# Rebalancing the output-projection work between the second attention half and the closing phase

A Trainium2 kernel in Tile, reviewed for correctness before it was run.

## The reference

~~~python
import math
import jax, jax.numpy as jnp
from jax import lax
import numpy as np
D_MODEL = 1024
BATCH = 1
SEQ = 2048
DEPTH = 1
D_MIX = 2 * D_MODEL
ATTN_WIDTH = D_MIX // 2
V_HEAD_DIM = 128
QK_HEAD_DIM = V_HEAD_DIM // 2
ATTN_HEADS = ATTN_WIDTH // V_HEAD_DIM
Q_WIDTH = ATTN_HEADS * 2 * QK_HEAD_DIM
K_WIDTH = ATTN_HEADS * 2 * QK_HEAD_DIM
V_WIDTH = ATTN_HEADS * V_HEAD_DIM
LRU_WIDTH = D_MIX - ATTN_WIDTH
LRU_BLOCKS = 8
LRU_BLOCK = LRU_WIDTH // LRU_BLOCKS
LRU_C = 8.0
CONV_WIDTH = 4
Q_BLOCK = 128
NORM_EPS = 1e-6
IN_SPLITS = (Q_WIDTH, K_WIDTH, V_WIDTH, ATTN_WIDTH, LRU_WIDTH, LRU_WIDTH)
D_IN_PROJ = sum(IN_SPLITS)
SPLIT_POINTS = tuple(int(v) for v in np.cumsum(IN_SPLITS)[:-1])
kernel_name = "hymba_diffattn_rglru_sandwich"
def rmsnorm(x, g):
    xf = x.astype(jnp.float32)
    y = xf * lax.rsqrt(jnp.mean(xf * xf, axis=-1, keepdims=True) + NORM_EPS)
    return (y * g.astype(jnp.float32)).astype(x.dtype)
def lambda_init_for(layer_idx):
    return 0.8 - 0.6 * math.exp(-0.3 * layer_idx)
def diff_attention(q, k, v, lam):
    S = q.shape[1]
    scale = QK_HEAD_DIM ** -0.5
    outs = []
    for i in range(S // Q_BLOCK):
        q0 = i * Q_BLOCK
        end = q0 + Q_BLOCK
        s = jnp.einsum('bqhcd,bkhcd->bhcqk', q[:, q0:end], k[:, :end],
                       preferred_element_type=jnp.float32) * scale
        qpos = q0 + jnp.arange(Q_BLOCK)
        kpos = jnp.arange(end)
        causal = kpos[None, :] <= qpos[:, None]
        p = jax.nn.softmax(jnp.where(causal, s, -jnp.inf), axis=-1)
        w = p[:, :, 0] - lam * p[:, :, 1]
        outs.append(jnp.einsum('bhqk,bkhe->bqhe', w, v[:, :end].astype(jnp.float32)))
    return jnp.concatenate(outs, axis=1)
def causal_depthwise_conv(x, w, b):
    y = lax.conv_general_dilated(
        x, w[:, None, :].astype(x.dtype), window_strides=(1,), padding=[(CONV_WIDTH - 1, 0)],
        dimension_numbers=('NWC', 'WIO', 'NWC'), feature_group_count=x.shape[-1])
    return y + b.astype(x.dtype)
def _lin_combine(c1, c2):
    a1, b1 = c1
    a2, b2 = c2
    return a1 * a2, a2 * b1 + b2
def rg_lru(xc, w_r, b_r, w_i, b_i, lam_param):
    B, S, _ = xc.shape
    xb = xc.reshape(B, S, LRU_BLOCKS, LRU_BLOCK).astype(jnp.float32)
    r = jax.nn.sigmoid(jnp.einsum('bsnc,ncd->bsnd', xb, w_r.astype(jnp.float32)).reshape(B, S, LRU_WIDTH)
                       + b_r.astype(jnp.float32))
    gi = jax.nn.sigmoid(jnp.einsum('bsnc,ncd->bsnd', xb, w_i.astype(jnp.float32)).reshape(B, S, LRU_WIDTH)
                        + b_i.astype(jnp.float32))
    log_a = -LRU_C * r * jax.nn.softplus(-lam_param.astype(jnp.float32))
    a = jnp.exp(log_a)
    mult = jnp.sqrt(jnp.maximum(-jnp.expm1(2.0 * log_a), 0.0))
    bterm = mult * gi * xc.astype(jnp.float32)
    _, h = lax.associative_scan(_lin_combine, (a, bterm), axis=1)
    return h
def setup_inputs(seed: int = 0) -> dict:
    key = jax.random.key(seed)
    ks = jax.random.split(key, 20)
    f32 = jnp.float32
    x = jax.random.normal(ks[0], (BATCH, SEQ, D_MODEL), f32)
    pre_norm_g = 1.0 + 0.05 * jax.random.normal(ks[1], (DEPTH, D_MODEL), f32)
    w_in = jax.random.normal(ks[2], (DEPTH, D_MODEL, D_IN_PROJ), f32) * D_MODEL ** -0.5
    lambda_q1 = 0.1 * jax.random.normal(ks[3], (DEPTH, QK_HEAD_DIM), f32)
    lambda_k1 = 0.1 * jax.random.normal(ks[4], (DEPTH, QK_HEAD_DIM), f32)
    lambda_q2 = 0.1 * jax.random.normal(ks[5], (DEPTH, QK_HEAD_DIM), f32)
    lambda_k2 = 0.1 * jax.random.normal(ks[6], (DEPTH, QK_HEAD_DIM), f32)
    subln_g = 1.0 + 0.05 * jax.random.normal(ks[7], (DEPTH, V_HEAD_DIM), f32)
    conv_w = jax.random.normal(ks[8], (DEPTH, CONV_WIDTH, LRU_WIDTH), f32) * CONV_WIDTH ** -0.5
    conv_b = 0.02 * jax.random.normal(ks[9], (DEPTH, LRU_WIDTH), f32)
    w_rgate = jax.random.normal(ks[10], (DEPTH, LRU_BLOCKS, LRU_BLOCK, LRU_BLOCK), f32) * LRU_BLOCK ** -0.5
    b_rgate = 0.02 * jax.random.normal(ks[11], (DEPTH, LRU_WIDTH), f32)
    w_igate = jax.random.normal(ks[12], (DEPTH, LRU_BLOCKS, LRU_BLOCK, LRU_BLOCK), f32) * LRU_BLOCK ** -0.5
    b_igate = 0.02 * jax.random.normal(ks[13], (DEPTH, LRU_WIDTH), f32)
    a0 = jax.random.uniform(ks[14], (DEPTH, LRU_WIDTH), f32, 0.9, 0.999)
    s0 = a0 ** (1.0 / LRU_C)
    lru_lambda = jnp.log(s0) - jnp.log1p(-s0)
    w_out = jax.random.normal(ks[15], (DEPTH, D_MIX, D_MODEL), f32) * D_MIX ** -0.5
    post_norm_g = 1.0 + 0.05 * jax.random.normal(ks[16], (DEPTH, D_MODEL), f32)
    return {"x": x, "pre_norm_g": pre_norm_g, "w_in": w_in,
            "lambda_q1": lambda_q1, "lambda_k1": lambda_k1,
            "lambda_q2": lambda_q2, "lambda_k2": lambda_k2, "subln_g": subln_g,
            "conv_w": conv_w, "conv_b": conv_b,
            "w_rgate": w_rgate, "b_rgate": b_rgate, "w_igate": w_igate, "b_igate": b_igate,
            "lru_lambda": lru_lambda, "w_out": w_out, "post_norm_g": post_norm_g}
def reference(x, pre_norm_g, w_in, lambda_q1, lambda_k1, lambda_q2, lambda_k2, subln_g,
              conv_w, conv_b, w_rgate, b_rgate, w_igate, b_igate, lru_lambda, w_out, post_norm_g):
    B, S, _ = x.shape
    for l in range(DEPTH):
        h = rmsnorm(x, pre_norm_g[l])
        proj = jnp.einsum('bsd,de->bse', h, w_in[l])
        q, k, v, g_attn, x_lru, g_lru = jnp.split(proj, SPLIT_POINTS, axis=-1)
        lam_init = lambda_init_for(l)
        lam = (jnp.exp(jnp.sum(lambda_q1[l].astype(jnp.float32) * lambda_k1[l].astype(jnp.float32)))
               - jnp.exp(jnp.sum(lambda_q2[l].astype(jnp.float32) * lambda_k2[l].astype(jnp.float32)))
               + lam_init)
        qh = q.reshape(B, S, ATTN_HEADS, 2, QK_HEAD_DIM)
        kh = k.reshape(B, S, ATTN_HEADS, 2, QK_HEAD_DIM)
        vh = v.reshape(B, S, ATTN_HEADS, V_HEAD_DIM)
        o = diff_attention(qh, kh, vh, lam)
        o = rmsnorm(o, subln_g[l]) * (1.0 - lam_init)
        y_attn = o.reshape(B, S, ATTN_WIDTH).astype(x.dtype) * jax.nn.silu(g_attn)
        xc = causal_depthwise_conv(x_lru, conv_w[l], conv_b[l])
        hr = rg_lru(xc, w_rgate[l], b_rgate[l], w_igate[l], b_igate[l], lru_lambda[l])
        y_lru = hr.astype(x.dtype) * jax.nn.silu(g_lru)
        y = jnp.concatenate([y_attn, y_lru], axis=-1)
        y = jnp.einsum('bse,ed->bsd', y, w_out[l])
        x = x + rmsnorm(y, post_norm_g[l])
    return x
_drawn_inputs = setup_inputs
def setup_inputs(seed=0):
    import zlib
    import numpy as np
    out = dict(_drawn_inputs(seed))
    spreads = {}
    factors = {'lambda_q1': 3.679,
     'lambda_k1': 2.674,
     'lambda_q2': 64.0,
     'b_rgate': 28.146,
     'b_igate': 8.0}
    for name, (base, spread) in spreads.items():
        noise = np.random.default_rng([zlib.crc32(name.encode()), seed]).standard_normal(out[name].shape)
        drawn = base * np.exp(spread * noise) if base else spread * noise
        out[name] = __import__('jax').numpy.asarray(drawn.astype(out[name].dtype))
    for name, factor in factors.items():
        out[name] = (out[name] * factor).astype(out[name].dtype)
    return out
~~~

## The kernel before

This version passed the check below.

Parts that the change does not touch are left out, as marked.

~~~python
from contextlib import ExitStack
import concourse.bass as bass
import concourse.tile as tile
from concourse import mybir
from concourse._compat import with_exitstack
from concourse.masks import make_identity
F32 = mybir.dt.float32
F32R = mybir.dt.float32r
BF16 = mybir.dt.bfloat16
I32 = mybir.dt.int32
AF = mybir.ActivationFunctionType
ALU = mybir.AluOpType
AX = mybir.AxisListType
PSUM = bass.MemoryType.PSUM
DRAM = bass.MemoryType.DRAM
P = 128
S = 2048
D = 1024
KC = D // P
H = 8
CH = 512
NJ = S // CH
NB = 8
EPS = 1e-6
LAM_INIT = 0.2
MASKED = -1.0e38
SP = 512
NSA = 3
WB = 4
T_AT = 0.9
FA = 10
FB = 8.25
YR = 1
FE = 8
FY = 0
SY = 0
SW = 1
# ... lines 38 to 44 left out
):
    nc = tc.nc
    x2, out2, w_in2, w_out2 = x[0], out[0], w_in[0], w_out[0]
    const = ctx.enter_context(tc.tile_pool(name="const", bufs=1))
    dram = ctx.enter_context(tc.tile_pool(name="scratch", bufs=1, space=DRAM))
    def grid(name, shape, a, b):
        return [[dram.tile(shape, F32, name=f"{name}{i}_{j}") for j in range(b)] for i in range(a)]
# ... lines 52 to 56 left out
    ya_s = [dram.tile([P, H, CH], F32, name=f"ya_s{j}") for j in range(NJ)]
    yl_s = [dram.tile([P, NB, CH], F32, name=f"yl_s{j}") for j in range(NJ)]
    part_s = [[dram.tile([P, D], F32, name=f"part_s{r}_{i}") for i in range((8, 16)[r])] for r in range(2)]
    def split(hi, lo, src):
        nc.gpsimd.tensor_scalar(out=hi, in0=src, scalar1=1.0, scalar2=1.0, op0=ALU.mult, op1=ALU.mult)
        nc.gpsimd.tensor_tensor(out=lo, in0=src, in1=hi.bitcast(F32), op=ALU.subtract)
# ... lines 63 to 84 left out
    ident = const.tile([P, P], F32, name="ident")
    make_identity(nc, ident)
    mask16 = const.tile([P, CH], BF16, name="mask16")
    nc.vector.memset(mask16, 0.0)
    ones2 = const.tile([P, 2], F32, name="ones2")
    nc.vector.memset(ones2, 1.0)
    par = const.tile([P, 80], F32, name="par")
    neglam = const.tile([P, 1], F32, name="neglam")
    csub = const.tile([P, 1], F32, name="csub")
    sc1 = const.tile([P, NB], F32, name="sc1")
    hbr = const.tile([P, NB], F32, name="hbr")
    hbi = const.tile([P, NB], F32, name="hbi")
    su = {}
    def setup_loads(pool):
        rows = su["rows"] = pool.tile([80, P], F32, tag="rows", name="rows", bufs=1)
        lq = su["lq"] = pool.tile([P, 4, 64], F32, tag="lq", name="lq", bufs=1)
# ... lines 101 to 106 left out
    def setup():
        rows, lq = su["rows"], su["lq"]
        with tc.tile_pool(name="setup", bufs=1) as sp, tc.tile_pool(name="setup_ps", bufs=1, space=PSUM) as spp:
            m32 = sp.tile([P, P], F32, name="m32")
# ... lines 111 to 115 left out
            pt = spp.tile([P, 80], F32, name="pt")
            nc.tensor.transpose(pt[:, 0:65], rows[0:65, :], ident[0:65, 0:65])
            nc.vector.tensor_copy(out=par[:, 0:65], in_=pt[:, 0:65])
            lp = sp.tile([P, 2, 64], F32, name="lp")
            nc.vector.tensor_tensor(out=lp, in0=lq[:, 0:4:2, :], in1=lq[:, 1:4:2, :], op=ALU.mult)
            ls = sp.tile([P, 2], F32, name="ls")
# ... lines 122 to 131 left out
            t = [sp.tile([P, NB], F32, name=f"spl{i}") for i in range(5)]
# ... lines 133 to 154 left out
    w_p = p1.enter_context(tc.tile_pool(name="w", bufs=3, side="right"))
    hB_p = p1.enter_context(tc.tile_pool(name="hB", bufs=1, side="right"))
    pst = ExitStack()
    st_p = pst.enter_context(tc.tile_pool(name="st", bufs=2, side="right"))
    pA = ExitStack()
    hA_p = pA.enter_context(tc.tile_pool(name="hA", bufs=1, side="right"))
    hh = [(hA_p if j < 2 else hB_p).tile([P, KC, CH], F32R, name=f"hh{j}") for j in range(NJ)]
    hl = [(hA_p if j < 2 else hB_p).tile([P, KC, CH], F32R, name=f"hl{j}") for j in range(NJ)]
    tails = const.tile([P, NB, 8], F32, name="tails")
    def load_w(c0):
        raw = w_p.tile([P, KC, P], F32, tag="wraw", name="wraw", bufs=2)
        nc.sync.dma_start(out=raw, in_=w_in2[:, c0:c0 + P].rearrange("(k p) c -> p k c", p=P))
        return raw
    def split2(hi, lo, src):
        nc.vector.tensor_copy(out=hi, in_=src)
        nc.gpsimd.tensor_tensor(out=lo, in0=src, in1=hi.bitcast(F32), op=ALU.subtract)
    def split3(hi, lo, src, e):
        nc.vector.tensor_copy(out=hi, in_=src)
        (nc.vector if e else nc.gpsimd).tensor_tensor(out=lo, in0=src, in1=hi.bitcast(F32), op=ALU.subtract)
    class Weights:
# ... lines 175 to 179 left out
        def split(self, i):
            if i < len(self.cols) and i not in self.done:
                self.raw(i)
                hi = w_p.tile([P, KC, P], F32R, tag="whi", name="whi")
                lo = w_p.tile([P, KC, P], F32R, tag="wlo", name="wlo")
# ... lines 185 to 195 left out
    def proj(pool, wt, j):
        ps = pool.tile([P, CH], F32, tag="ps", name="ps")
# ... lines 198 to 200 left out
    def evac_split(ps, scale):
        both = st_p.tile([P, 2, CH], F32R, tag="hilo", name="hilo")
# ... lines 203 to 219 left out
    def put_g(ps, j, h):
        st = st_p.tile([P, CH], F32, tag="st", name="st", bufs=2)
# ... lines 222 to 227 left out
    def lru_tools(lp, ps_p, ps_g, half):
        def new(tag, dt=F32, bufs=2, n=CH):
            return lp.tile([P, n], dt, tag=tag, name=tag, bufs=bufs)
        gw = {}
        def load_gw(n):
            rw = lp.tile([P, 2, P], F32, tag="gwraw", name="gwraw", bufs=1)
            nc.sync.dma_start(out=rw[:, 0, :], in_=w_rgate[0, n])
            nc.sync.dma_start(out=rw[:, 1, :], in_=w_igate[0, n])
            gwh = lp.tile([P, 2, P], F32R, tag="gwh", name="gwh", bufs=1)
            gwl = lp.tile([P, 2, P], F32R, tag="gwl", name="gwl", bufs=1)
            split2(gwh, gwl, rw)
            gw[n] = (gwh, gwl)
        def conv(n, px, st):
            xpad = new("xpad", n=CH + 4)
            if st["xprev"] is None:
# ... lines 243 to 258 left out
        def gate_mm(n, u):
# ... lines 260 to 262 left out
            for e in range(2):
                gp.append(ps_g.tile([P, CH], F32, tag=f"pg{e}", name=f"pg{e}"))
            for m, (a, b) in enumerate(((gwh, xch), (gwl, xch), (gwh, xcl))):
                for e in range(2):
                    nc.tensor.matmul(out=gp[e], lhsT=a[:, e, :], rhs=b, start=(m == 0), stop=(m == 2))
            return gp
        def recur(n, j, u, gp, st):
            xc = u[0]
            tr, ti = new("tr", bufs=1), new("ti", bufs=1)
            nc.scalar.activation(out=tr, in_=gp[0], func=AF.Tanh, scale=0.5, bias=hbr[:, n:n + 1])
            nc.scalar.activation(out=ti, in_=gp[1], func=AF.Tanh, scale=0.5, bias=hbi[:, n:n + 1])
            s1 = sc1[:, n:n + 1]
            a = new("a")
            nc.scalar.activation(out=a, in_=tr, func=AF.Exp, scale=s1, bias=s1)
            nc.scalar.activation(out=tr, in_=tr, func=AF.Tanh, scale=s1, bias=s1)
            m2 = new("m2", bufs=1)
            nc.gpsimd.tensor_tensor(out=m2, in0=a, in1=a, op=ALU.mult)
            nc.vector.scalar_tensor_tensor(out=m2, in0=m2, scalar=1.0, in1=tr, op0=ALU.add, op1=ALU.mult)
            nc.vector.tensor_scalar(out=m2, in0=m2, scalar1=-1.0, scalar2=0.0, op0=ALU.mult, op1=ALU.max)
            nc.scalar.activation(out=m2, in_=m2, func=AF.Sqrt, scale=0.25)
            nc.vector.scalar_tensor_tensor(out=m2, in0=ti, scalar=1.0, in1=m2, op0=ALU.add, op1=ALU.mult)
            nc.gpsimd.tensor_tensor(out=xc, in0=m2, in1=xc, op=ALU.mult)
            hs = new("hs")
            nc.vector.tensor_tensor_scan(
                out=hs, data0=a, data1=xc, initial=0.0 if st["hprev"] is None else st["hprev"],
                op0=ALU.mult, op1=ALU.add,
            )
            st["hprev"] = hs[:, CH - 1:CH]
            tg = st["tg"].pop(j)
            nc.vector.scalar_tensor_tensor(out=tg, in0=hs, scalar=0.5, in1=tg, op0=ALU.mult, op1=ALU.mult)
            nc.sync.dma_start(out=yl_s[j][:, n, :], in_=tg)
        def run(n, wts, pos, prev):
            st = {"xprev": None, "hprev": None, "tg": {}}
            if half:
                st["xprev"], st["hprev"] = tails[:, n, 0:4], tails[:, n, 4:5]
            js = (2, 3) if half else (0, 1)
            late = None
            for j in js:
                px = proj(ps_p, wts.done[pos], j)
                if prev:
                    prev()
                    prev = None
                if j == js[1]:
                    wts.split(pos + 3)
                u = conv(n, px, st)
                if late:
                    recur(*late, gate_mm(n, late[2]), st)
                pg = proj(ps_p, wts.done[pos + 1], j)
                tg = new("tg")
                st["tg"][j] = tg
                nc.scalar.activation(out=tg, in_=pg, func=AF.Tanh, scale=0.5)
                nc.vector.scalar_tensor_tensor(out=tg, in0=tg, scalar=1.0, in1=pg, op0=ALU.add, op1=ALU.mult)
                late = (n, j, u)
                if j == js[0]:
                    wts.raw(pos + 2)
                    wts.raw(pos + 3)
                    wts.split(pos + 2)
            wts.raw(pos + 4)
            def end():
                recur(*late, gate_mm(n, late[2]), st)
                if not half:
                    nc.vector.tensor_copy(out=tails[:, n, 0:4], in_=st["xprev"])
                    nc.vector.tensor_copy(out=tails[:, n, 4:5], in_=st["hprev"])
                if n + 1 < NB:
                    load_gw(n + 1)
            return end
        return load_gw, run
    def lru_cols(n):
        return [(4 * D + n * P, None, n), (5 * D + n * P, None, n)]
    def attention(prs, kv_p, pools, nsb, per_slot, kbufs, vbufs, p1bufs):
        NS = len(prs)
        nmax = (prs[-1] + 1) * 256
        kst, vst, qst, gst, lch, wts = {}, {}, {}, {}, {}, {}
        def load_k(h, j):
            t = kv_p.tile([P, 2, CH], F32R, tag="ks", name="ks", bufs=kbufs)
# ... lines 338 to 340 left out
        def load_v(h, j):
            c0 = (h % 4) * P
            t = a_p.tile([P, 2, 4, P], F32R, tag="vs", name="vs", bufs=vbufs)
# ... lines 344 to 348 left out
        def load_q(h, pr):
            t0 = (pr % 2) * 256
            t = kv_p.tile([P, 2, 2, 256], F32R, tag="qs", name="qs", bufs=2)
# ... lines 352 to 356 left out
        def load_g(h, j):
            t = a_p.tile([P, CH], F32, tag="gt", name="gt", bufs=2)
            nc.sync.dma_start(out=t, in_=g_s[h][j])
            gst[h, j] = t
        def pieces(u):
            n = (2 * u[1] + u[2] + 1) * P
            return n, [(c0, min(n, c0 + SP)) for c0 in range(0, n, SP)]
        sc, negm, pex = {}, {}, {}
        def score_mm(u, pi):
# ... lines 366 to 368 left out
            ps = ps_s.tile([P, SP], F32, tag="s", name="s")
            for b0 in range(c0, c1, CH):
                nk = max(256, min(CH, c1 - b0))
                for m, qq in enumerate(qst[h, pr]):
                    nc.tensor.matmul(
                        out=ps[:, b0 - c0:b0 - c0 + nk], lhsT=qq[:, c, t * P:(t + 1) * P],
# ... lines 375 to 377 left out
        def score_max(u, pi):
            n, pcs = pieces(u)
            c0, c1 = pcs[pi]
            if pi == 0:
                negm[u] = e_p.tile([P, 1], F32, tag="nm", name="nm", bufs=4)
            if pi == 0:
                sc[u, "mx"] = e_p.tile([P, 4], F32, tag="mx", name="mx", bufs=4)
            mx = sc[u, "mx"]
            s = sc[u, pi][:, 0:c1 - c0]
            if pi < len(pcs) - 1:
                nc.vector.tensor_reduce(out=mx[:, pi:pi + 1], in_=s, axis=AX.X, op=ALU.max)
                return
            nc.vector.tensor_tensor_reduce(
                out=s, in0=s, in1=mask16[:, CH - (c1 - c0):], scale=1.0, scalar=MASKED, op0=ALU.add, op1=ALU.max,
                accum_out=mx[:, pi:pi + 1],
            )
            nc.vector.tensor_reduce(out=negm[u], in_=mx[:, 0:pi + 1], axis=AX.X, op=ALU.max, negate=True)
        def score_exp(u):
            h, pr, t, c = u
            n, pcs = pieces(u)
            p = e_p.tile([P, nmax], F32, tag=f"p{c}", name=f"p{c}", bufs=(5, p1bufs)[c])
            pex[u] = p
            if (h, pr // 2) not in lch:
                lch[h, pr // 2] = e_p.tile([P, 4, 2], F32, tag="lch", name="lch", bufs=3)
            if c == 0 and len(pcs) > 1:
                sc[u[:3]] = e_p.tile([P, 2, 4], F32, tag="ls", name="ls", bufs=3)
            for pi, (c0, c1) in enumerate(pcs):
                if len(pcs) == 1:
                    acc = lch[h, pr // 2][:, (2 * pr + t) % 4, c:c + 1]
# ... lines 407 to 411 left out
        def combine(h, pr, t):
# ... lines 413 to 418 left out
            rr = e_p.tile([P, 2], F32, tag="rr", name="rr", bufs=3)
# ... lines 420 to 424 left out
            nc.vector.scalar_tensor_tensor(
                out=p0[:, 0:n], in0=p1[:, 0:n], scalar=rr[:, 1:2], in1=p0[:, 0:n], op0=ALU.mult, op1=ALU.add,
            )
            wts[h, pr, t] = p0
        tw, po = {}, {}
        def transpose_w(h, pr, b):
            pw = ps_w.tile([P, CH], F32, tag="pw", name="pw")
            cells = [(2 * b, 0), (2 * b, 1), (2 * b + 1, 0), (2 * b + 1, 1)]
            if b == pr:
                cells.pop(2)
            for i, (kb, t) in enumerate(cells):
                nc.tensor.transpose(pw[:, i * P:(i + 1) * P], wts[h, pr, t][:, kb * P:(kb + 1) * P], ident)
            n = len(cells) * P
            wh = a_p.tile([P, CH], F32R, tag="wh", name="wh", bufs=WB)
            wl = a_p.tile([P, CH], F32R, tag="wl", name="wl", bufs=WB)
            nc.scalar.activation(out=wh[:, 0:n], in_=pw[:, 0:n], func=AF.Copy)
            nc.vector.tensor_tensor(
                out=wl[:, 0:n], in0=pw[:, 0:n], in1=wh[:, 0:n].bitcast(F32), op=ALU.subtract,
            )
            tw[h, pr, b] = (wh, wl)
        def values(h, pr, b, e):
            j = pr // 2
            if pr % 2 == 0 and b == 0 and e == 0:
                po[h, j] = ps_o.tile([P, CH], F32, tag="o", name="o")
# ... lines 449 to 451 left out
            vh, vl = vst[h, kb // 4]
            if b == pr and e == 1:
                w0, w1, oo = 256, 384, o0 + P
            else:
                w0, w1, oo = 256 * e, 256 * e + 256, o0
            for m, (a, w) in enumerate(((vh, wh), (vl, wh), (vh, wl))):
                nc.tensor.matmul(
                    out=po[h, j][:, oo:oo + w1 - w0], lhsT=a[:, kb % 4, :], rhs=w[:, w0:w1],
                    start=(kb == 0 and m == 0), stop=(kb == 2 * pr + 1 and m == 2),
                )
        nrm = {}
        def norm1(h, j):
            sq = a_p.tile([P, CH], F32, tag="sq", name="sq", bufs=1)
            yt = a_p.tile([P, CH], F32, tag="yt", name="yt", bufs=1)
            o = po.pop((h, j))
            nc.scalar.activation(out=sq, in_=o, func=AF.Square)
            nc.vector.scalar_tensor_tensor(
                out=yt, in0=o, scalar=csub, in1=gst.pop((h, j)), op0=ALU.mult, op1=ALU.mult,
            )
            nrm[h, j] = (sq, yt)
        def norm2(h, j):
            sq, yt = nrm[h, j]
            pm = ps_w.tile([P, CH], F32, tag="pw", name="pm")
# ... lines 475 to 478 left out
            f = a_p.tile([P, 4, 4], F32, tag="f4", name="f4", bufs=2)
            l0 = lch.pop((h, j))[:, :, 0]
            nc.vector.scalar_tensor_tensor(out=f[:, 0, :], in0=l0, scalar=EPS, in1=l0, op0=ALU.mult, op1=ALU.mult)
            nc.vector.scalar_tensor_tensor(
                out=f[:, 1, :], in0=pm[:, 0:8:2], scalar=1.0 / P, in1=f[:, 0, :], op0=ALU.mult, op1=ALU.add,
            )
            rsqrt(f[:, 2, :], f[:, 1, :], f[:, 3, :])
# ... lines 486 to 488 left out
        def norm4(h, j):
            rb = a_p.tile([P, P, 4], F32, tag="sq", name="rb", bufs=1)
            nc.sync.dma_start(out=rb, in_=r_s[h][j].partition_broadcast(P))
            nrm[h, j] = (rb, nrm[h, j][1])
        def norm5(h, j):
            rb, yt = nrm[h, j]
            y4 = yt.rearrange("p (t q) -> p t q", t=4)
            nc.gpsimd.tensor_tensor(out=y4, in0=y4, in1=rb.rearrange("p q t -> p t q"), op=ALU.mult)
        def norm6(h, j):
            nc.sync.dma_start(out=ya_s[j][:, h, :], in_=nrm.pop((h, j))[1])
        units = [(h, pr, t, c) for h in range(H) for pr in prs for t in range(2) for c in range(2)]
        U = len(units)
        todo = {}
        def later(s, fn, *a):
            todo.setdefault(max(s, 0), []).append((fn, a))
        for p in range(H * NS):
            h, pr = p // NS, prs[p % NS]
# ... lines 506 to 523 left out
        for h in range(H):
            for j in range(prs[-1] // 2 + 1):
                s0 = 4 * (h * NS + max(0, 2 * j - prs[0]))
                if s0 == 0:
                    early.append((h, j))
                else:
                    later(s0 - 7, "K", h, j)
                    later(s0 - 1, "VV", h, j)
        for h, j in early:
            load_k(h, j)
        load_q(0, prs[0])
        yield
        e_p, a_p, ps_s, ps_w, ps_o, fill = pools
        for h, j in early:
            load_v(h, j)
        for k in range(len(pieces(units[0])[1])):
            score_mm(units[0], k)
            score_max(units[0], k)
        owed = 0
        for s in range(U + 12):
            ops = todo.get(s, [])
# ... lines 545 to 548 left out
            for k, fn in (("K", load_k), ("VV", load_v), ("Q", load_q), ("G", load_g)):
                run(k, fn)
            u = units[s] if s < U else None
            nx = units[s + 1] if s + 1 < U else None
            na = len(pieces(u)[1]) if u else 0
            npc = len(pieces(nx)[1]) if nx else 0
            if u:
                score_exp(u)
            tp = 0.15 + SP / 1200.0
            free = [0.0 if k < nsb - na else tp * (k - nsb + 1 + na) + 0.1 for k in range(npc)]
            ts = [a for k, a in ops if k == "T"]
            vs = [a + (e,) for k, a in ops if k == "V" for e in range(2)]
            owed += per_slot(s)
            nf = int(owed)
            clock, k = 0.0, 0
            while k < npc or ts or vs or nf > 0:
                if k < npc and (free[k] <= clock or not (vs or ts or nf > 0)):
                    score_mm(nx, k)
                    score_max(nx, k)
                    clock = max(clock, free[k]) + 0.43 * SP / CH
                    k += 1
                elif ts and clock >= T_AT:
                    transpose_w(*ts.pop(0))
                    clock += 0.43
                elif nf > 0:
                    r = next(fill, "end")
                    if r == "end":
                        nf = 0
                    elif r == "group":
                        owed -= 1
                        nf = 0 if k < npc or s < U else nf
                    else:
                        nf -= 1
                        owed -= 1
                    clock += 0.216
                elif vs and not ts:
                    values(*vs.pop(0))
                    clock += 0.33
                elif ts:
                    transpose_w(*ts.pop(0))
                    clock += 0.43
            run("C", combine)
            run("N1", norm1)
            run("N2", norm2)
            run("N3", norm3)
            run("N4", norm4)
            run("N5", norm5)
            run("N6", norm6)
        for _ in fill:
            pass
    def attention_of(half):
        st = ExitStack()
        kv_p = st.enter_context(tc.tile_pool(name="kv" + half, bufs=2, side="right"))
        pools = []
        if half == "A":
            gen = attention(range(0, 4), kv_p, pools, NSA, lambda s: FA, 4, 4, 2)
        else:
            gen = attention(range(4, 8), kv_p, pools, 4 * CH // SP, lambda s: FB if s > 1 else 6, 6, 5, 1)
        next(gen)
        return st, pools, gen
    lightA = [light("k", 0), light("q", 0), light("g", 0)]
    for h in range(1, H):
# ... lines 611 to 613 left out
    for n in range(NB):
        jobs.append(lru_cols(n))
        if rest:
            jobs.append(rest[0:2])
            rest = rest[2:]
    stream = lightA[0:8] + [blk for job in jobs if isinstance(job, list) for blk in job]
    wA = Weights([b[0] for b in stream])
    with tc.tile_pool(name="ps_p", bufs=4, space=PSUM) as ps_p:
        with tc.tile_pool(name="xin", bufs=2) as xp, tc.tile_pool(name="ps_t", bufs=2, space=PSUM) as ps_t:
            gb = xp.tile([P, D], F32, tag="gb", name="gb", bufs=1)
            xts, hts = {}, {}
            def load_x(i):
                if i < S // P and i not in xts:
                    xts[i] = xp.tile([P, D], F32, tag="xt", name="xt", bufs=4)
                    nc.sync.dma_start(out=xts[i], in_=x2[i * P:(i + 1) * P, :])
            stat = {}
            def stats_x(i0, n):
                f = xp.tile([P, 4, 4], F32, tag="ss", name="ss", bufs=3)
                for t in range(n):
                    nc.scalar.activation(
                        out=hl[3][:, 0:2, :], in_=xts[i0 + t].rearrange("p (a b) -> p a b", a=2),
                        func=AF.Square, accum_out=f[:, 0, t:t + 1],
                    )
                    stat[i0 + t] = f[:, 2, t:t + 1]
                nc.vector.tensor_scalar(
                    out=f[:, 1, 0:n], in0=f[:, 0, 0:n], scalar1=1.0 / D, scalar2=EPS, op0=ALU.mult, op1=ALU.add,
                )
                rsqrt(f[:, 2, 0:n], f[:, 1, 0:n], f[:, 3, 0:n])
            def norm_x(i):
                ht = xp.tile([P, D], F32, tag="ht", name="ht", bufs=2)
# ... lines 644 to 648 left out
            def transpose_x(i):
                ht, j, t0 = hts.pop(i), i // 4, (i % 4) * P
                for kq in range(2):
                    pt = ps_t.tile([P, 4, P], F32, tag="pt", name="pt")
# ... lines 653 to 655 left out
                    o_lo = hl[j][:, kq * 4:kq * 4 + 4, t0:t0 + P]
                    nc.scalar.activation(out=o_hi, in_=pt, func=AF.Copy)
                    nc.vector.tensor_tensor(out=o_lo, in0=pt, in1=o_hi.bitcast(F32), op=ALU.subtract)
            load_x(0)
            load_x(1)
# ... lines 661 to 671 left out
            def half(b, j, e):
                wA.split(b)
                if e == 0:
                    first[b, j] = ps_p.tile([P, CH], F32, tag="ps", name="ps")
# ... lines 676 to 714 left out
        with tc.tile_pool(name="wv", bufs=1) as vp:
            vw = {}
            def load_v(g):
                vh = vp.tile([P, KC, CH], F32R, tag="vh", name="vh")
                vl = vp.tile([P, KC, CH], F32R, tag="vl", name="vl")
# ... lines 720 to 725 left out
            def run_v(g, i):
                vh, vl = vw[g]
                j, t0 = i // 4, (i % 4) * P
                ps = ps_p.tile([P, CH], F32, tag="ps", name="ps")
# ... lines 730 to 762 left out
        with tc.tile_pool(name="lruA", bufs=2) as lp, tc.tile_pool(name="ps_g", bufs=1, space=PSUM) as ps_g:
# ... lines 764 to 795 left out
    with ExitStack() as pa:
        pkv, pools, run_attention = attA
        pa.callback(pkv.close)
        e_p = pa.enter_context(tc.tile_pool(name="expA", bufs=2))
        a_p = pa.enter_context(tc.tile_pool(name="attA", bufs=2))
        ps_s = pa.enter_context(tc.tile_pool(name="ps_sA", bufs=NSA, space=PSUM))
        ps_w = pa.enter_context(tc.tile_pool(name="ps_wA", bufs=2, space=PSUM))
        ps_o = pa.enter_context(tc.tile_pool(name="ps_oA", bufs=1, space=PSUM))
        ps_f = pa.enter_context(tc.tile_pool(name="ps_fA", bufs=2, space=PSUM))
        def fill_proj():
            for i, (c0, put, h) in enumerate(lightB):
                wB.split(i + 2)
                for j in (2, 3):
                    ps = ps_f.tile([P, CH], F32, tag="ps", name="ps")
# ... lines 810 to 816 left out
                    else:
                        vt = st_p.tile([P, CH], F32, tag="st", name="vt", bufs=2)
                        nc.scalar.activation(out=vt, in_=ps, func=AF.Copy)
                        yield "group"
                        pv = ps_w.tile([P, CH], F32, tag="pw", name="pv")
# ... lines 822 to 836 left out
    f_p = pf.enter_context(tc.tile_pool(name="fill", bufs=2))
    wsets = [(1, 0), (1, 1), (0, 0), (0, 1)]
    wo, wraw = {}, {}
    def raw_wo(r, nh, k):
        raw = f_p.tile([P, CH], F32, tag="woraw", name="woraw", bufs=4)
        nc.sync.dma_start(out=raw, in_=w_out2[r * D + k * P:r * D + (k + 1) * P, nh * CH:(nh + 1) * CH])
        wraw[r, nh, k] = raw
    def load_wo(r, nh, k):
        if (r, nh, k) not in wraw:
            raw_wo(r, nh, k)
        raw = wraw.pop((r, nh, k))
        hi = f_p.tile([P, CH], F32R, tag=f"woh{k}", name=f"woh{k}", bufs=1)
        lo = f_p.tile([P, CH], F32R, tag=f"wol{k}", name=f"wol{k}", bufs=1)
        nc.scalar.activation(out=hi, in_=raw, func=AF.Copy)
        nc.gpsimd.tensor_tensor(out=lo, in0=raw, in1=hi.bitcast(F32), op=ALU.subtract)
        wo[r, nh, k] = (hi, lo)
    def load_y(r, i):
        raw = f_p.tile([P, 8, P], F32, tag="yraw", name="yraw", bufs=YR)
        nc.sync.dma_start(out=raw, in_=(ya_s, yl_s)[r][i // 4][:, :, (i % 4) * P:(i % 4 + 1) * P])
        yh = f_p.tile([P, 8, P], F32R, tag="yh", name="yh")
        yl = f_p.tile([P, 8, P], F32R, tag="yl", name="yl")
        return (yh, yl), [(yh[:, k:k + 2], yl[:, k:k + 2], raw[:, k:k + 2]) for k in range(0, 8, 2)]
    pgt = f_p.tile([P, D], F32, name="pgt", bufs=1)
    def finish(pool, i, yv, bufs, halves, eng):
        ss = pool.tile([P, 6], F32, tag="ss", name="ss", bufs=6)
        def squares(c):
            s = slice(c * CH, (c + 1) * CH)
            junk = pool.tile([P, CH], F32, tag="fo", name="junk", bufs=bufs)
            nc.scalar.activation(out=junk, in_=yv[:, s], func=AF.Square, accum_out=ss[:, (5, 0)[c]:(6, 1)[c]])
            eng.tensor_tensor(out=yv[:, s], in0=yv[:, s], in1=pgt[:, s], op=ALU.mult)
        def rest():
            xt = pool.tile([P, D], F32, tag="xt", name="xt", bufs=bufs)
            nc.sync.dma_start(out=xt, in_=x2[i * P:(i + 1) * P, :])
            squares(0)
            nc.vector.tensor_tensor(out=ss[:, 0:1], in0=ss[:, 0:1], in1=ss[:, 5:6], op=ALU.add)
            rsqrt1(ss, D)
            for c0 in range(0, D, D // halves):
                s = slice(c0, c0 + D // halves)
                nc.vector.scalar_tensor_tensor(
                    out=xt[:, s], in0=yv[:, s], scalar=ss[:, 3:4], in1=xt[:, s], op0=ALU.mult, op1=ALU.add,
                )
                nc.sync.dma_start(out=out2[i * P:(i + 1) * P, s], in_=xt[:, s])
        squares(1)
        return rest
    with tc.tile_pool(name="lruB", bufs=2) as lp, tc.tile_pool(name="ps_pB", bufs=4, space=PSUM) as ps_p, \
            tc.tile_pool(name="ps_gB", bufs=1, space=PSUM) as ps_g:
        load_gw, lru_run = lru_tools(lp, ps_p, ps_g, 1)
        load_gw(0)
        pos = len(lightB)
        end = None
        for n in range(NB):
            wB.split(pos)
            wB.split(pos + 1)
            end = lru_run(n, wB, pos, end)
            if n >= 4:
                load_wo(1, 0, 2 * (n - 4))
# ... lines 893 to 895 left out
        attB = attention_of("B")
        end()
    ys, yvs, ends = {}, {}, {}
    with ExitStack() as pb:
        pkv, pools, run_attention = attB
        pb.callback(pkv.close)
        e_p = pb.enter_context(tc.tile_pool(name="expB", bufs=2, side="right"))
        a_p = pb.enter_context(tc.tile_pool(name="attB", bufs=2, side="right"))
        ps_s = pb.enter_context(tc.tile_pool(name="ps_sB", bufs=4 * CH // SP, space=PSUM))
        ps_w = pb.enter_context(tc.tile_pool(name="ps_wB", bufs=2, space=PSUM))
        ps_o = pb.enter_context(tc.tile_pool(name="ps_oB", bufs=1, space=PSUM))
        ps_f = pb.enter_context(tc.tile_pool(name="ps_fB", bufs=1, space=PSUM))
        groups = [(r, nh, i) for r, nh in wsets for i in range((8, 16)[r])] + [(0, 1, 8)]
        def fill_out():
            ysp, parts = load_y(*groups[0][::2])
            for p in parts:
                split(*p)
            nc.sync.dma_start(out=pgt, in_=post_norm_g[0].partition_broadcast(P))
            for g, (r, nh, i) in enumerate(groups):
                ps = ps_f.tile([P, CH], F32, tag="f", name="f")
                yh, yl = ysp
                nxt = groups[g + 1] if g + 1 < len(groups) else None
                if nxt:
                    ysp, parts = load_y(*nxt[::2])
                part = None
                c0 = nh * CH
                if i >= 8 and r == 0:
                    yv = f_p.tile([P, D], F32, tag="yv", name="yv", bufs=1)
                    nc.sync.dma_start(out=yv, in_=part_s[1][i])
                    part = yv[:, CH:]
                    ys[i], yvs[i] = ysp, yv
                elif r == 0:
                    if nh:
                        yv = f_p.tile([P, D], F32, tag="yv", name="yv", bufs=1)
                        nc.sync.dma_start(out=yv[:, 0:CH], in_=part_s[0][i][:, 0:CH])
                    part = f_p.tile([P, CH], F32, tag="part", name="part", bufs=1)
                    nc.sync.dma_start(out=part, in_=part_s[1][i][:, c0:c0 + CH])
                for k in range(8):
                    hi, lo = wo[r, nh, k]
                    for m, (a, b) in enumerate(((yh, hi), (yl, hi), (yh, lo))):
                        nc.tensor.matmul(
                            out=ps, lhsT=a[:, k, :], rhs=b, start=(k == 0 and m == 0), stop=(k == 7 and m == 2),
                        )
                        if (k, m) != (7, 2):
                            yield
                    after = groups[g + 2] if g + 2 < len(groups) else None
                    if k == 3 and after and after[:2] != nxt[:2]:
                        for kk in range(4):
                            raw_wo(*after[:2], kk)
                    if nxt and nxt[:2] != (r, nh):
                        load_wo(*nxt[:2], k)
                        if k < 4:
                            raw_wo(*nxt[:2], k + 4)
                    if k % 2 and nxt:
                        split(*parts[k // 2])
                if r == 0 and nh == 1:
                    nc.vector.tensor_tensor(out=yv[:, CH:], in0=ps, in1=part, op=ALU.add)
                    ends[i] = finish(f_p, i, yv, 1, 1, nc.gpsimd if i < FE else nc.vector)
                    if i < 8:
                        ends.pop(i)()
                else:
                    st = f_p.tile([P, CH], F32, tag="fo", name="fo", bufs=1)
                    if part:
                        nc.vector.tensor_tensor(out=st, in0=ps, in1=part, op=ALU.add)
                        nc.sync.dma_start(out=part_s[0][i][:, 0:CH], in_=st)
                    else:
                        nc.scalar.activation(out=st, in_=ps, func=AF.Copy)
                        nc.sync.dma_start(out=part_s[1][i][:, c0:c0 + CH], in_=st)
                yield "group"
        pools += [e_p, a_p, ps_s, ps_w, ps_o, fill_out()]
        for _ in run_attention:
            pass
    with ExitStack() as p3:
        y_p = p3.enter_context(tc.tile_pool(name="y", bufs=2))
        ps_y = p3.enter_context(tc.tile_pool(name="ps_y", bufs=6, space=PSUM))
        def load_ya(i):
            raw = y_p.tile([P, 8, P], F32, tag="yraw3", name="yraw3")
            nc.sync.dma_start(out=raw, in_=ya_s[i // 4][:, :, (i % 4) * P:(i % 4 + 1) * P])
            yh = y_p.tile([P, 8, P], F32R, tag="yh3", name="yh3", bufs=6)
            yl = y_p.tile([P, 8, P], F32R, tag="yl3", name="yl3", bufs=6)
            split3(yh, yl, raw, SY)
            ys[i] = (yh, yl)
        def out_mm(i, w):
            ps = ps_y.tile([P, CH], F32, tag="y", name="ps_y")
            yh, yl = ys[i]
            for k in range(8):
                hi, lo = w[k]
                for m, (a, b) in enumerate(((yh, hi), (yl, hi), (yh, lo))):
                    nc.tensor.matmul(
                        out=ps, lhsT=a[:, k, :], rhs=b, start=(k == 0 and m == 0), stop=(k == 7 and m == 2),
                    )
            return ps
        w1 = [wo[0, 1, k] for k in range(8)]
        w0 = []
        def right(i):
            yvs[i] = y_p.tile([P, D], F32, tag="yv3", name="yv3", bufs=5)
            nc.sync.dma_start(out=yvs[i], in_=part_s[1][i])
            ps = out_mm(i, w1)
            nc.vector.tensor_tensor(out=yvs[i][:, CH:], in0=ps, in1=yvs[i][:, CH:], op=ALU.add)
            ends[i] = finish(y_p, i, yvs[i], 2, 1 + (i == 15), nc.vector if FY else nc.gpsimd)
        def left(i):
            ps = out_mm(i, w0)
            nc.vector.tensor_tensor(out=yvs[i][:, 0:CH], in0=ps, in1=yvs[i][:, 0:CH], op=ALU.add)
            ends.pop(i)()
        load_ya(9)
        load_ya(10)
        for i in range(9, 12):
            for k in ((0, 1, 2), (3, 4, 5), (6, 7))[i - 9]:
                raw = y_p.tile([P, CH], F32, tag="woraw3", name="woraw3")
                nc.sync.dma_start(out=raw, in_=w_out2[k * P:(k + 1) * P, 0:CH])
                hi = y_p.tile([P, CH], F32R, name=f"w3h{k}", bufs=1)
                lo = y_p.tile([P, CH], F32R, name=f"w3l{k}", bufs=1)
                split3(hi, lo, raw, SW)
                w0.append((hi, lo))
            right(i)
            load_ya(i + 2)
        for i in range(8, 16):
            left(i)
            if i < 12:
                right(i + 4)
                if i + 6 < 16:
                    load_ya(i + 6)
    pf.close()
_INS = [
    "x", "pre_norm_g", "w_in", "lambda_q1", "lambda_k1", "lambda_q2", "lambda_k2", "subln_g", "conv_w", "conv_b",
    "w_rgate", "b_rgate", "w_igate", "b_igate", "lru_lambda", "w_out", "post_norm_g",
]
_OUTS = [((1, S, D), "float32")]
def kernel(**inputs):
# ... lines 1025 to 1031 left out
    for name in _INS:
        a = _np.ascontiguousarray(inputs[name])
        arrays[f"in_{name}_dram"] = a
        args.append(nc.dram_tensor(f"in_{name}_dram", a.shape, _mybir.dt.from_np(a.dtype), kind="ExternalInput").ap())
    for i, (shape, dtype) in enumerate(_OUTS):
        dt = _mybir.dt.from_np(_np.dtype(dtype))
        args.append(nc.dram_tensor(f"out_{i}_dram", shape, dt, kind="ExternalOutput").ap())
# ... lines 1039 to 1041 left out
    got = tuple(r.results[0][f"out_{i}_dram"] for i in range(len(_OUTS)))
    return got[0]
~~~

## The change

The change moves more of the output projection into the filler work that runs beside the second attention half. Rows 8 to 11 now get their right-hand column half there, gated by a `ya_done` set and resumed in the attention tail at a controlled rate. The partial sums go back into `part_s[1]`. The closing phase then loads and splits the remaining `w_out` weights up front through the ACT queue, does both halves of rows 12 to 15, and does only the left half of rows 8 to 11. Pool sides and buffer counts are rearranged to make room.

~~~diff
--- before.py
+++ after.py
@@ -328,8 +328,9 @@
             return end
         return load_gw, run
     def lru_cols(n):
         return [(4 * D + n * P, None, n), (5 * D + n * P, None, n)]
+    ya_done = set()
     def attention(prs, kv_p, pools, nsb, per_slot, kbufs, vbufs, p1bufs):
         NS = len(prs)
         nmax = (prs[-1] + 1) * 256
         kst, vst, qst, gst, lch, wts = {}, {}, {}, {}, {}, {}
@@ -495,8 +496,9 @@
             y4 = yt.rearrange("p (t q) -> p t q", t=4)
             nc.gpsimd.tensor_tensor(out=y4, in0=y4, in1=rb.rearrange("p q t -> p t q"), op=ALU.mult)
         def norm6(h, j):
             nc.sync.dma_start(out=ya_s[j][:, h, :], in_=nrm.pop((h, j))[1])
+            ya_done.add((h, j))
         units = [(h, pr, t, c) for h in range(H) for pr in prs for t in range(2) for c in range(2)]
         U = len(units)
         todo = {}
         def later(s, fn, *a):
@@ -557,10 +559,11 @@
             tp = 0.15 + SP / 1200.0
             free = [0.0 if k < nsb - na else tp * (k - nsb + 1 + na) + 0.1 for k in range(npc)]
             ts = [a for k, a in ops if k == "T"]
             vs = [a + (e,) for k, a in ops if k == "V" for e in range(2)]
-            owed += per_slot(s)
-            nf = int(owed)
+            owed += per_slot(s) if s < U + 8 else 0
+            nf = int(owed) if s < U else 0
+            tail_fill = int(owed) if s >= U else 0
             clock, k = 0.0, 0
             while k < npc or ts or vs or nf > 0:
                 if k < npc and (free[k] <= clock or not (vs or ts or nf > 0)):
                     score_mm(nx, k)
@@ -573,8 +576,10 @@
                 elif nf > 0:
                     r = next(fill, "end")
                     if r == "end":
                         nf = 0
+                    elif r == "wait":
+                        nf = 0
                     elif r == "group":
                         owed -= 1
                         nf = 0 if k < npc or s < U else nf
                     else:
@@ -586,8 +591,13 @@
                     clock += 0.33
                 elif ts:
                     transpose_w(*ts.pop(0))
                     clock += 0.43
+            for _ in range(tail_fill):
+                r = next(fill, "end")
+                if r in ("end", "wait"):
+                    break
+                owed -= 1
             run("C", combine)
             run("N1", norm1)
             run("N2", norm2)
             run("N3", norm3)
@@ -602,9 +612,9 @@
         pools = []
         if half == "A":
             gen = attention(range(0, 4), kv_p, pools, NSA, lambda s: FA, 4, 4, 2)
         else:
-            gen = attention(range(4, 8), kv_p, pools, 4 * CH // SP, lambda s: FB if s > 1 else 6, 6, 5, 1)
+            gen = attention(range(4, 8), kv_p, pools, 4 * CH // SP, lambda s: (9.4 if s > 1 else 6) if s < 128 else 3, 6, 5, 1)
         next(gen)
         return st, pools, gen
     lightA = [light("k", 0), light("q", 0), light("g", 0)]
     for h in range(1, H):
@@ -904,30 +914,33 @@
         ps_s = pb.enter_context(tc.tile_pool(name="ps_sB", bufs=4 * CH // SP, space=PSUM))
         ps_w = pb.enter_context(tc.tile_pool(name="ps_wB", bufs=2, space=PSUM))
         ps_o = pb.enter_context(tc.tile_pool(name="ps_oB", bufs=1, space=PSUM))
         ps_f = pb.enter_context(tc.tile_pool(name="ps_fB", bufs=1, space=PSUM))
-        groups = [(r, nh, i) for r, nh in wsets for i in range((8, 16)[r])] + [(0, 1, 8)]
+        v_p = pb.enter_context(tc.tile_pool(name="rowB", bufs=2, side="right"))
+        groups = [(r, nh, i) for r, nh in wsets for i in range((8, 16)[r])] + [(0, 1, i) for i in range(8, 12)]
         def fill_out():
             ysp, parts = load_y(*groups[0][::2])
             for p in parts:
                 split(*p)
             nc.sync.dma_start(out=pgt, in_=post_norm_g[0].partition_broadcast(P))
             for g, (r, nh, i) in enumerate(groups):
+                if ysp is None:
+                    while (H - 1, i // 4) not in ya_done:
+                        yield "wait"
+                    ysp, parts = load_y(r, i)
+                    for p in parts:
+                        split(*p)
                 ps = ps_f.tile([P, CH], F32, tag="f", name="f")
                 yh, yl = ysp
                 nxt = groups[g + 1] if g + 1 < len(groups) else None
-                if nxt:
+                ysp, parts = None, ()
+                if nxt and (nxt[0] or nxt[2] < 8 or (H - 1, nxt[2] // 4) in ya_done):
                     ysp, parts = load_y(*nxt[::2])
                 part = None
                 c0 = nh * CH
-                if i >= 8 and r == 0:
-                    yv = f_p.tile([P, D], F32, tag="yv", name="yv", bufs=1)
-                    nc.sync.dma_start(out=yv, in_=part_s[1][i])
-                    part = yv[:, CH:]
-                    ys[i], yvs[i] = ysp, yv
-                elif r == 0:
-                    if nh:
-                        yv = f_p.tile([P, D], F32, tag="yv", name="yv", bufs=1)
+                if r == 0:
+                    if nh and i < 8:
+                        yv = v_p.tile([P, D], F32, tag="yv", name="yv")
                         nc.sync.dma_start(out=yv[:, 0:CH], in_=part_s[0][i][:, 0:CH])
                     part = f_p.tile([P, CH], F32, tag="part", name="part", bufs=1)
                     nc.sync.dma_start(out=part, in_=part_s[1][i][:, c0:c0 + CH])
                 for k in range(8):
@@ -945,35 +958,35 @@
                     if nxt and nxt[:2] != (r, nh):
                         load_wo(*nxt[:2], k)
                         if k < 4:
                             raw_wo(*nxt[:2], k + 4)
-                    if k % 2 and nxt:
+                    if k % 2 and parts:
                         split(*parts[k // 2])
-                if r == 0 and nh == 1:
+                if r == 0 and nh == 1 and i < 8:
                     nc.vector.tensor_tensor(out=yv[:, CH:], in0=ps, in1=part, op=ALU.add)
-                    ends[i] = finish(f_p, i, yv, 1, 1, nc.gpsimd if i < FE else nc.vector)
-                    if i < 8:
-                        ends.pop(i)()
+                    finish(f_p, i, yv, 1, 1, nc.gpsimd)()
                 else:
                     st = f_p.tile([P, CH], F32, tag="fo", name="fo", bufs=1)
                     if part:
                         nc.vector.tensor_tensor(out=st, in0=ps, in1=part, op=ALU.add)
-                        nc.sync.dma_start(out=part_s[0][i][:, 0:CH], in_=st)
+                        nc.sync.dma_start(
+                            out=part_s[1][i][:, CH:] if i >= 8 else part_s[0][i][:, 0:CH], in_=st,
+                        )
                     else:
                         nc.scalar.activation(out=st, in_=ps, func=AF.Copy)
                         nc.sync.dma_start(out=part_s[1][i][:, c0:c0 + CH], in_=st)
                 yield "group"
         pools += [e_p, a_p, ps_s, ps_w, ps_o, fill_out()]
         for _ in run_attention:
             pass
     with ExitStack() as p3:
-        y_p = p3.enter_context(tc.tile_pool(name="y", bufs=2))
+        y_p = p3.enter_context(tc.tile_pool(name="y", bufs=2, side="right"))
         ps_y = p3.enter_context(tc.tile_pool(name="ps_y", bufs=6, space=PSUM))
         def load_ya(i):
             raw = y_p.tile([P, 8, P], F32, tag="yraw3", name="yraw3")
             nc.sync.dma_start(out=raw, in_=ya_s[i // 4][:, :, (i % 4) * P:(i % 4 + 1) * P])
-            yh = y_p.tile([P, 8, P], F32R, tag="yh3", name="yh3", bufs=6)
-            yl = y_p.tile([P, 8, P], F32R, tag="yl3", name="yl3", bufs=6)
+            yh = y_p.tile([P, 8, P], F32R, tag="yh3", name="yh3", bufs=5)
+            yl = y_p.tile([P, 8, P], F32R, tag="yl3", name="yl3", bufs=5)
             split3(yh, yl, raw, SY)
             ys[i] = (yh, yl)
         def out_mm(i, w):
             ps = ps_y.tile([P, CH], F32, tag="y", name="ps_y")
@@ -986,36 +999,50 @@
                     )
             return ps
         w1 = [wo[0, 1, k] for k in range(8)]
         w0 = []
-        def right(i):
+        def load_w0(k):
+            raw = y_p.tile([P, CH], F32, tag="woraw3", name="woraw3", bufs=8)
+            nc.scalar.dma_start(out=raw, in_=w_out2[k * P:(k + 1) * P, 0:CH])
+            return raw
+        def split_w0(k, raw):
+            hi = y_p.tile([P, CH], F32R, name=f"w3h{k}", bufs=1)
+            lo = y_p.tile([P, CH], F32R, name=f"w3l{k}", bufs=1)
+            nc.scalar.activation(out=hi, in_=raw, func=AF.Copy)
+            nc.vector.tensor_tensor(out=lo, in0=raw, in1=hi.bitcast(F32), op=ALU.subtract)
+            w0.append((hi, lo))
+        def begin(i):
             yvs[i] = y_p.tile([P, D], F32, tag="yv3", name="yv3", bufs=5)
             nc.sync.dma_start(out=yvs[i], in_=part_s[1][i])
+        def right(i):
             ps = out_mm(i, w1)
             nc.vector.tensor_tensor(out=yvs[i][:, CH:], in0=ps, in1=yvs[i][:, CH:], op=ALU.add)
-            ends[i] = finish(y_p, i, yvs[i], 2, 1 + (i == 15), nc.vector if FY else nc.gpsimd)
         def left(i):
+            ends[i] = finish(y_p, i, yvs[i], 2, 1 + (i == 11), nc.gpsimd)
             ps = out_mm(i, w0)
             nc.vector.tensor_tensor(out=yvs[i][:, 0:CH], in0=ps, in1=yvs[i][:, 0:CH], op=ALU.add)
             ends.pop(i)()
-        load_ya(9)
-        load_ya(10)
-        for i in range(9, 12):
-            for k in ((0, 1, 2), (3, 4, 5), (6, 7))[i - 9]:
-                raw = y_p.tile([P, CH], F32, tag="woraw3", name="woraw3")
-                nc.sync.dma_start(out=raw, in_=w_out2[k * P:(k + 1) * P, 0:CH])
-                hi = y_p.tile([P, CH], F32R, name=f"w3h{k}", bufs=1)
-                lo = y_p.tile([P, CH], F32R, name=f"w3l{k}", bufs=1)
-                split3(hi, lo, raw, SW)
-                w0.append((hi, lo))
+        raws = [load_w0(k) for k in range(8)]
+        for k, raw in enumerate(raws):
+            split_w0(k, raw)
+        load_ya(12)
+        load_ya(13)
+        begin(12)
+        begin(13)
+        for i in range(12, 16):
+            if i < 14:
+                load_ya(i + 2)
+                begin(i + 2)
+            elif i == 14:
+                load_ya(8)
+                begin(8)
             right(i)
-            load_ya(i + 2)
-        for i in range(8, 16):
+        for i in range(8, 12):
+            left(i + 4)
+            if i < 11:
+                load_ya(i + 1)
+                begin(i + 1)
             left(i)
-            if i < 12:
-                right(i + 4)
-                if i + 6 < 16:
-                    load_ya(i + 6)
     pf.close()
 _INS = [
     "x", "pre_norm_g", "w_in", "lambda_q1", "lambda_k1", "lambda_q2", "lambda_k2", "subln_g", "conv_w", "conv_b",
     "w_rgate", "b_rgate", "w_igate", "b_igate", "lru_lambda", "w_out", "post_norm_g",
~~~

## The check

The check is the build for the chip, then a run in the instruction-level simulator with its race detector on. The run must end, and the outputs must be finite and agree with the reference within bounds. The ways it can end:

A. it passes
B. a data race: two accesses to the same memory (SBUF, PSUM or DRAM) that nothing orders, a PSUM bank conflict among them
C. a semaphore race: a wait that different increments can meet, or an increment or clear that is not ordered with a wait and can change what the wait sees
D. deadlock or hang: instructions wait on each other for ever, whether the build finds the cycle, the simulator stops, or the run times out
E. NaN or inf turns up in an output or on the way
F. wrong values: finite, but they differ from the reference by more than the check allows
G. a read of memory that was never written or still holds another tile's data, or an access out of bounds
H. the build refuses the kernel: no space, an operand or instruction that the hardware rules do not allow, or a check of the builder such as low-precision accumulation
I. the chip stops the program with an error

## The review, before the run

**SBUF during the second attention half (least trusted).** `v_p` adds two 4 KiB `yv` slots, while `f_p` loses one. Bytes per partition from the visible tags:
- `f_p`: `woraw` 8192, `woh`/`wol` 32768, `yraw` 4096, `yh`/`yl` 16384, `pgt` 4096, `part` 2048, `fo` 2048, `xt` 4096, `ss` 192. The sum is 73920.
- `kvB` 32768, `attB` 45184, `expB` 49696, `rowB` 8192, visible const tiles about 2304.

The total is 212064. The Trainium skill (SBUF page) gives about 208 KiB usable, about 212,800. That leaves about 750 bytes for tiles in omitted lines. Those lines look like matmuls, DMAs and helpers that take their scratch as arguments, so it should fit, narrowly. During the earlier LRU phase `f_p` is 4 KiB smaller than before.

**SBUF in the closing phase.** `yh3`/`yl3` fall from 6 to 5 slots (−8 KiB). `woraw3` grows from 2 to 8 (+12 KiB). `f_p` is 4 KiB smaller. The total is about 207488, the same as before. The right side is free by then, because `pb` closes `rowB`, `attB`, `expB` and then `kvB`.

**Reading `ya_s[2]` before it is written.** Rows 8 to 11 need every head's block.
- The prefetch requires `(H - 1, nxt[2] // 4) in ya_done`. Otherwise `ysp` stays `None`, and the group start loops on `yield "wait"`.
- `ya_done.add((h, j))` follows the `norm6` DMA, and head 7 is last. The load is therefore traced after all eight writes, and Tile orders it.
- Half A adds only j = 0 and 1, so it cannot open the gate for j = 2.

**Termination.**
- A "wait" sets `nf = 0` in the main loop and breaks the tail loop, so neither spins.
- The final `for _ in fill: pass` would spin only if `norm6(7, 2)` never ran. It runs within the `U + 12` slots, as the old version needed too.
- The first 48 groups take 1152 steps, reached near slot 123. Later steps wait, `owed` accumulates, and the remainder drains in the tail.
- With `nf = 0` for `s >= U`, pending `ts` and `vs` still advance through the last branches.

**Half A.** It shares the new tail code, but `fill_proj` does not yield "wait" in the lines shown, and the closing drain still finishes it.

**`part_s[1][i][:, CH:]` updated in place.** It is read into `part`, added into `st`, then written back. The write depends on the add, which depends on the read. `begin(i)` reads the whole tile later. Tile tracks DRAM tiles, so the read-after-write and write-after-write pairs are ordered. `part_s[0]` is indexed only for i < 8.

**Row coverage.**
- Rows 0 to 7 finish in the filler.
- Rows 12 to 15 get `right` then `left`.
- Rows 8 to 11 get only `left`, their right half already holding both contributions. No term is doubled or dropped.

**Closing-phase slots.**
- `yv3` and `yh3`/`yl3` each have 5. Rows 12, 13, 14, 15 and 8 fill them; `left(12)` precedes `load_ya(9)` and `begin(9)`, and the pattern repeats for 10 and 11.
- All eight `woraw3` loads have their own slots.
- `w1` stays valid because `f_p` closes last.

**Statistics order.** `finish` now runs `squares(1)` at the start of `left`. It touches `yv[:, CH:]`, complete by then; the left add touches `0:CH`. `squares(0)` still follows the add.

**Filler slots.** The delayed path loads and splits all four parts before the matmuls. The empty tuple guards `parts[k // 2]`. `fo`, `part` and `xt` have one slot each but are used in sequence.

**PSUM.** Banks in half B are 4 + 2 + 1 + 1 = 8, unchanged. The closing phase uses 6. `ps_f` holds one accumulation group at a time.

**ACT-queue loads.** A plain uncast fp32 copy is legal on that queue. Reuse of the old right-side memory waits only on earlier work, so no cycle forms.

**Numerics.** The hi/lo split of the `w0` weights has the same form as `load_wo`. Only summation placement changes.

Chances: A 77, B 3, C 1, D 5, E 1, F 2, G 2, H 8, I 1.

Forecast: A.

## The result

The version passed the check. It also gave the right result on a Trainium2 chip.

## Which parts matter

Each of these was run through the same check:

- the change without its part at lines 949 to 969 (from `if k % 2 and nxt:`) of the kernel before: was refused by the build ("IndexError: tuple index out of range /   line 1067, in kernel: hymba_kernel(tc, *args) /   line 979, in hymba_kernel: for _ in run_attention:")

## Why

The riskiest place is the filler's read of `ya_s[2]` for rows 8 to 11. Those rows need all eight heads, and the faster pace moves the filler towards them.

`wsets` gives 16 + 16 + 8 + 8 = 48 groups before row 8. Each costs 24 steps, 23 plain yields and one `"group"`. With 6 steps in slots 0 and 1, the start of `(0, 1, 7)` at step 1128 falls near slot 121 at 9.4 per slot. At the old 8.25 it falls near slot 137. Half B has 128 units, and the last eight belong to pairs 6 and 7 of head 7. So at slot 121 the scores for `(7, 2)` have only just been issued, and its `norm6` can still be ahead.

`ya_done.add((h, j))` sits directly after the DMA in `norm6`. Both the prefetch condition and `while (H - 1, i // 4) not in ya_done:` test it while the kernel is being built. The load is therefore written after all eight writes, and the recorded dependency orders it. Without the gate the load would come before head 7's write. That variant was not run.

The one run with a part left out shows that the delayed path is really taken. It restored the old `if k % 2 and nxt:` along with the lines after it, and the build stopped with "IndexError: tuple index out of range". In the printed code this fits `parts[k // 2]` on the empty tuple, because `load_y` returns a list and `part_s` holds lists.

The tuple can be empty with `nxt` set only when `nxt` is a row of 8 to 11 and the gate is closed. Once group `(0, 1, 8)` has passed its loop, the gate is open for rows 9 to 11 too, since all of them divide to 2. So the failure belongs to group `(0, 1, 7)`, at its first odd `k`, which is 1. The gate was closed when that group began. `if k % 2 and parts:` skips the splits there, and the next group loads and splits all four parts itself.

The same restored lines hold a second hazard that the run never reached. The old condition `if r == 0 and nh == 1:` has no `i < 8`, so rows 8 to 11 would add their sum into `yv`, which still names row 7's tile, because a new `yv` is made only under `if nh and i < 8:`. The new code writes `part_s[1][i][:, CH:]` for them.

A wait cannot hold the build up. `"wait"` sets `nf = 0` in the slot loop and breaks the tail loop. `norm6` for `(7, 2)` is issued inside the `U + 12` slots, before `for _ in fill:` drains the rest.

The in-place update of `part_s[1][i]` is a chain: a load into `part`, an add into `st`, a store. `begin(i)` reads the tile later, after the filler has been drained. Each row gets each term once. Rows 12 to 15 run `right` then `left`. Rows 8 to 11 run only `left`.

In the closing phase `yv3`, `yh3` and `yl3` have five slots. Rows 12 to 15 and 8 fill them, and `left(i + 4)` comes before the next `begin`. `squares(1)` in `finish` touches only the finished right half.

The build's acceptance shows that SBUF has room. It does not give the margin. No run separates the pool moves, the buffer counts or the ACT-queue weight loads, so each one's necessity is not run.

## On a chip

The version gave the right result on a Trainium2 chip, so nothing about correctness in that run is left open; repeated runs and timing are not shown. The Trainium skill's page on DMA says that DMAs from the SP and ACT queues share the same engines and that only a wait on the completion semaphore orders a read after a write. The round trips through `ya_s` and `part_s` therefore rest on generated waits that are not printed here.

## The review in hindsight

The forecast was right. The deciding step was the pairing of the gate with the write: "The load is therefore traced after all eight writes, and Tile orders it", together with the check that a wait spins in neither loop. The left-out run supports its reading that the filler arrives before the gate opens.

One sentence is loose: "The empty tuple guards `parts[k // 2]`." The empty tuple is the danger and the condition `and parts` is the guard. The left-out run fails where that condition is missing. The review also did not work out that only group `(0, 1, 7)` can meet the empty tuple while `nxt` is set, which its slot count nearly gave.

The space estimate reached the right verdict, but the spare bytes were not confirmed by any run.

## What to carry to other kernels

When a prefetch becomes conditional, follow the "not fetched" value to every later use in the same iteration and the next. Here one old condition, `nxt` in place of `parts`, made the build fail. When a filler's pace is raised, count its steps against the slot where its input is written. If the order is no longer certain, put the gate on the point in the code where the write is issued. Such a gate fixes the order in which the code is traced; the wait on the chip must still come from the dependency that Tile records.
